# A change to a kernel

A Trainium2 kernel in raw Bass for eight cores. Each change is traced through the code before it is run; then its result is given, and at the end why.

## The inputs

From the reference program:

~~~python
D_MODEL = 1024
BATCH = 16
SEQ = 256
DEPTH = 1
DEC_BATCH = 2
DEC_SEQ = 1024
PAST_LEN = 512
GRID_W = 64
ML_HEADS = 4
ML_HEAD_DIM = D_MODEL // ML_HEADS
ML_WIDTH = ML_HEADS * ML_HEAD_DIM
DA_HEADS = 8
DA_HEAD_DIM = D_MODEL // (2 * DA_HEADS)
DA_V_DIM = 2 * DA_HEAD_DIM
DA_QK_WIDTH = 2 * DA_HEADS * DA_HEAD_DIM
DA_WIDTH = DA_HEADS * DA_V_DIM
D_FF = 2816
N_MOD = 9
N_GATE_COLS = 4 * ML_HEADS
CHUNK = 128
Q_BLOCK = 128
ROPE_BASE = 10000.0
EPS = 1e-6
IN_SIZES = (ML_WIDTH, ML_WIDTH, ML_WIDTH, ML_WIDTH, N_GATE_COLS,
            DA_QK_WIDTH, DA_QK_WIDTH, DA_WIDTH, D_MODEL, D_MODEL)
D_IN = 4 * ML_WIDTH + N_GATE_COLS + 2 * DA_QK_WIDTH + DA_WIDTH + 2 * D_MODEL
def setup_inputs(seed: int = 0) -> dict:
    key = jax.random.key(seed)
    ks = iter(jax.random.split(key, 48))
    nrm = lambda shape, s: jax.random.normal(next(ks), shape, jnp.float32) * s
    D, F = D_MODEL, D_FF
    i_b = nrm((DEPTH, 2, 1, ML_HEADS), 0.1)
    f_b = jnp.linspace(3.0, 6.0, ML_HEADS) + nrm((DEPTH, 2, 1, ML_HEADS), 0.1)
    return {
        'x_prompt': nrm((BATCH, SEQ, D), 1.0),
        'x_sample': nrm((DEC_BATCH, DEC_SEQ, D), 1.0),
        'c': nrm((DEC_BATCH, D), 1.0),
        'cache_k': nrm((DEC_BATCH, DEPTH, PAST_LEN, DA_HEADS, 2, DA_HEAD_DIM), 1.0),
        'cache_v': nrm((DEC_BATCH, DEPTH, PAST_LEN, DA_HEADS, DA_V_DIM), 1.0),
        'state_C': nrm((DEC_BATCH, DEPTH, 2, ML_HEADS, ML_HEAD_DIM, ML_HEAD_DIM), 0.05),
        'state_n': nrm((DEC_BATCH, DEPTH, 2, ML_HEADS, ML_HEAD_DIM), 0.1),
        'state_m': nrm((DEC_BATCH, DEPTH, 2, ML_HEADS), 1.0),
        'c_ctx': nrm((D,), 1.0),
        'w_ada': nrm((DEPTH, D, N_MOD * D), 0.5 * D ** -0.5),
        'b_ada': nrm((DEPTH, N_MOD * D), 0.02),
        'g_norm': 1.0 + nrm((DEPTH, 3, D), 0.05),
        'ffn1_w1': nrm((DEPTH, D, F), D ** -0.5),
        'ffn1_w3': nrm((DEPTH, D, F), D ** -0.5),
        'ffn1_w2': nrm((DEPTH, F, D), F ** -0.5),
        'ffn2_w1': nrm((DEPTH, D, F), D ** -0.5),
        'ffn2_w3': nrm((DEPTH, D, F), D ** -0.5),
        'ffn2_w2': nrm((DEPTH, F, D), F ** -0.5),
        'w_in': nrm((DEPTH, D, D_IN), D ** -0.5),
        'b_gate': jnp.concatenate([i_b, f_b], axis=2).reshape(DEPTH, N_GATE_COLS),
        'g_qn': 1.0 + nrm((DEPTH, DA_HEAD_DIM), 0.05),
        'g_kn': 1.0 + nrm((DEPTH, DA_HEAD_DIM), 0.05),
        'lam_q1': nrm((DEPTH, DA_HEAD_DIM), 0.1),
        'lam_k1': nrm((DEPTH, DA_HEAD_DIM), 0.1),
        'lam_q2': nrm((DEPTH, DA_HEAD_DIM), 0.1),
        'lam_k2': nrm((DEPTH, DA_HEAD_DIM), 0.1),
        'g_sub': 1.0 + nrm((DEPTH, DA_V_DIM), 0.05),
        'g_mh': 1.0 + nrm((DEPTH, ML_HEADS, ML_HEAD_DIM), 0.05),
        'w_br_m': nrm((DEPTH, ML_WIDTH, D), ML_WIDTH ** -0.5),
        'w_br_d': nrm((DEPTH, DA_WIDTH, D), DA_WIDTH ** -0.5),
        'w_out': nrm((DEPTH, D, D), D ** -0.5),
    }
~~~

## The kernel

This version passes the check below. Parts that the changes do not touch are left out, as marked.

~~~python
import math
from contextlib import ExitStack
import numpy as np
import concourse.bass as bass
import concourse.mybir as mybir
from concourse.bass_utils import run_bass_kernel_spmd
F32 = mybir.dt.float32
BF16 = mybir.dt.bfloat16
AF = mybir.ActivationFunctionType
ALU = mybir.AluOpType
AX = mybir.AxisListType
D = 1024
KC = 8
# ... lines 14 to 26 left out
CGS = (4, 4, 3, 4, 4, 3)
CG0 = (0, 4, 8, 11, 15, 19)
# ... lines 29 to 40 left out
    I, O = {}, {}
# ... lines 42 to 53 left out
        I[name] = nc.dram_tensor(name, list(shape), F32, kind="ExternalInput").ap()
# ... lines 55 to 60 left out
def allocate(nc, st):
    T = NS()
    def sb(name, shape, dt=F32, stack=st):
        return stack.enter_context(nc.sbuf_tensor(name, list(shape), dt))
    T.ps = [st.enter_context(nc.psum_tensor("ps%d" % i, [128, 512], F32)) for i in range(6)]
    T.pst = [st.enter_context(nc.psum_tensor("pst%d" % i, [128, 1024], BF16)) for i in range(2)]
    for nm in ("idf", "onesf"):
        T.__setattr__(nm, sb(nm, [128, 128]))
    T.idb = sb("idb", [128, 128], BF16)
    T.onesb = sb("onesb", [128, 128], BF16)
    T.mneg = [sb("mneg%d" % d, [128, 128], BF16) for d in range(2)]
    T.eps = sb("epst", [128, 1])
    T.ring = [sb("wring%d" % i, [128, 4096], BF16) for i in range(4)]
    T.stage = [sb("stage%d" % i, [128, D]) for i in range(2)]
    T.sqb = [sb("nm_sqb%d" % i, [128, 1024], BF16) for i in range(4)]
    T.rstd = [sb("nm_rstd%d" % i, [128, 512]) for i in range(2)]
    T.hh = sb("hh", [128, 3, KC, 512], BF16)
    T.x0 = sb("x0", [128, KC, 512])
    T.x1 = sb("x1", [128, KC, 256])
    T.silu_c = sb("silu_c", [128, 16], BF16)
    T.craw = sb("craw", [128, 16])
    T.bada = sb("bada", [128, 72])
    T.gnorm = sb("gnorm", [128, 24])
    T.mods = sb("mods", [128, 72, 2])
    T.modA = sb("modA", [128, 3, KC, 2])
    T.modB = sb("modB", [128, 3, KC, 2])
    T.modG = sb("modG", [128, 3, KC, 2])
    T.perm = sb("a_perm", [128, 128], BF16)
    T.blk = sb("a_blk", [128, 128], BF16)
    T.arena = sb("arena", [128, 106176 // 4])
    def at(off, shape, dt=F32, parts=128):
        n = math.prod(shape)
        w = n if dt == F32 else n // 2
        v = T.arena[0:parts, off // 4:off // 4 + w]
        if dt != F32:
            v = v.bitcast(dt)
        if len(shape) == 1:
            return v
        names = " ".join("abc"[:len(shape)])
        return v.rearrange("p (%s) -> p %s" % (names, names), **dict(zip("abc", shape)))
# ... lines 101 to 109 stand in the diff
    T.mh = [NS(), NS()]
    for B, qk, tk in zip(T.mh, (24576, 43008), (30720, 64000)):
# ... lines 112 to 116 left out
    T.nu = [at(49152 + 512 * i, [256], BF16, 64) for i in range(3)]
    T.colo = at(50688, [7, 64])
    T.colx = at(52480, [7, 64])
    T.Cb = [at(54272 + 1032 * d, [2, 258], BF16) for d in range(2)]
    T.ibc = [at(56336 + 512 * d, [256], BF16) for d in range(2)]
    T.qi = [at(57360 + 1024 * d, [2, 256], BF16) for d in range(2)]
    T.C0 = [at(59408 + 2048 * d, [2, 256]) for d in range(2)]
    T.gmh = at(63504, [8])
    T.n0 = at(63536, [16])
    T.gb = at(63600, [2], F32, 64)
    T.m0s = at(63608, [1], F32, 64)
    T.g1 = at(63616, [12], F32, 64)
    T.nn = at(63664, [32])
    T.r4 = at(63792, [3, 8])
    T.ss = at(63888, [2, 8])
    T.wg = at(64000, [6, KC, 64], BF16)
    T.gmu = at(70144, [1 + 2 * 768], F32, 64)
    T.FX = [at(76296 + 5120 * i, [512 + 768], F32, 64) for i in range(3)]
    T.FO = [at(91656 + 1536 * i, [128 + 256], F32, 64) for i in range(3)]
    T.CO = [at(96264 + 2048 * i, [128 + 256 + 128], F32, 64) for i in range(3)]
    T.WX, T.WO = T.FX[1], T.FX[2]
    T.Dm = [at(76288 + 4608 * i, [6, 384], BF16) for i in range(2)]
    T.kw = [at(85504 + 2048 * u, [2, 2, 256], BF16) for u in range(2)]
    T.sT = [at(89600 + 1536 * u, [2, 384], BF16) for u in range(3)]
    T.h = at(94208, [3, 512])
    T.hn = at(100352, [3, 512], BF16)
    T.junk = at(103424, [256], BF16)
    T.tf = T.rstd
    T.Co = [T.stage[i // 2][:, (i % 2) * 512:(i % 2 + 1) * 512] for i in range(4)]
    T.kcol = [at(104416 + 64 * i, [16]) for i in range(2)]
    T.lamt = at(104544, [4, 64])
    T.lsc = at(105568, [4])
    T.gat = at(105584, [3])
    T.lnq = at(105596, [1])
    T.ra = at(105600, [3, 8])
    T.ss2 = at(105696, [2, 8])
    T.sq = {"q0": T.sqb[0][:, 0:512], "k0": T.sqb[0][:, 512:1024], "k1": T.sqb[1][:, 0:512], "k2": T.sqb[1][:, 512:1024],
            "q1": T.sqb[2][:, 0:256]}
    T.xg = {"q1": T.sqb[2][:, 256:512], "k1": T.sqb[3][:, 0:512], "k2": T.sqb[3][:, 512:1024]}
    T.vst = [at(30816 + 2048 * i, [2, 256]) for i in range(2)]
    T.xraw = [at(34912 + 2048 * i, [512]) for i in range(2)]
    T.v2 = [at(off, [12, 2, 130], BF16) for off in (24576, 43008)]
    T.qT = [at(off, [NOWN], BF16) for off in (39008, 40544)]
    T.kT = [at(off, [1536], BF16) for off in (94688, 82144)]
    T.attT = at(12288, [KC, NOWN], BF16)
    T.Es = at(49248, [2, 12, 256], BF16)
    T.Ep = [at(61536 + 2048 * u, [2, 2, 256], BF16) for u in range(2)]
    T.ckT = at(65632, [8, 512], BF16)
    T.cv = at(73824, [4, 8, 130], BF16)
    T.kn = [at(85216 + 2048 * i, [512]) for i in range(2)]
    T.o = at(89312, [3, 256])
    T.t = [at(92384 + 1024 * i, [256]) for i in range(2)]
    T.ob = at(97760, [3, 256], BF16)
    T.rs = {"q0": at(99296, [512]), "k0": at(101344, [512]), "q1": at(103392, [256])}
    T.cos, T.sin = T.stage
    T.ta, T.tb = T.rstd
    T.mgw = [at(off, [4096], BF16) for off in (24576, 32768, 61440, 69632)]
    T.wow = [at(off, [4096], BF16) for off in (77824, 86016)]
    T.t2 = at(40960, [512])
    T.yT = at(43008, [KC, NOWN], BF16)
    T.sg = [at(55296 + 2048 * i, [512]) for i in range(2)]
    T.t1 = at(59392, [512])
    T.w2f = at(61120, [4 * NFF * 256], BF16)
    return T
def semaphores(nc, st):
    S = NS()
    for nm in (
        "pconst", "vconst",
        "ad_in", "ad_si", "ada", "mod0", "mod", "ad_mm", "ad_ev", "ad_tr", "ad_md",
        "nsq", "nss", "nrt", "nrx", "hh",
        "h1", "h3", "sil", "mul", "o", "res",
# ... lines 188 to 194 stand in the diff
        "g4", "sgm", "y", "wo", "x2",
        "yst",
        "ach", "vch", "pch",
    ):
# ... lines 199 to 204 stand in the diff
    S.mgw = many("mgw", 4)
    S.wow = many("wow", 2)
    S.nvs = many("nvs", 2)
    S.nks = many("nks", 2)
    S.cl = many("cl", 2)
    S.aw0 = many("aw0", 4)
    S.cst = many("cst", 4)
# ... lines 212 to 218 left out
    for cg in range(6):
# ... lines 220 to 229 left out
    for cg in range(6):
# ... lines 231 to 239 left out
def xpieces(T, g, own):
    if g == 0:
        return [(T.x0, 0, 512)]
    if g == 2:
        return [(T.x2, 0, 512)]
    return [(T.x1, 0, 256)] if own else [(T.x1, 0, 256), (T.x1b, 256, 256)]
# ... lines 246 to 267 left out
def core_tokens(h):
    D = lambda u: [("D", u, h, 0), ("D", u, h, 1)]
    ST = lambda u: [("ST", u, h, 0), ("ST", u, h, 1)]
    return ([("PF", h, 0)] + D(0) + [("S", 0, h), ("KT", 0, h), ("PF", h, 1)] + D(1) + [("S", 1, h), ("AV", 0, h), ("KT", 1, h)]
            + ST(0) + [("SQ", 0, h)] + D(2) + [("IB", h, 0), ("IB", h, 1), ("S", 2, h), ("AV", 1, h)] + ST(1)
            + [("SQ", 1, h), ("AV", 2, h)])
def weave(core, fills):
    out, k = [], 0
    for i, t in enumerate(core):
        while k * len(core) < (i + 1) * len(fills) and k < len(fills):
            out.append(fills[k])
            k += 1
        out.append(t)
# ... lines 281 to 287 stand in the diff
    out = [q[0], kk[0], q[1], ("MS", h, "q0"), kk[1], ("MS", h, "k0"), kk[2], ("MS", h, "q1"), ("KC", h), v[0], ("PM", h, "q1"), v[1],
           ("PM", h, "k1"), v[2], ("PM", h, "k2")]
    return [t for t in out if t]
# ... lines 291 to 298 left out
def mixer_order():
    F = lambda us: [("F",) + u for u in us]
    o = [("F", "o", c, g) for c in range(8) for g in range(2)]
    out = o[:8] + [("GPX",), ("GPO",)] + o[8:] + F(of_head(0, "qkv")) + F(of_head(1, "qk")) + [("GTX",), ("GTO",)] + F(of_head(0, "x"))
    q0, k0, _ = attn_fills(0)
    first = [("F", "av", 0, i) for i in range(6)] + q0 + k0
    rest = [F(of_head(1, "vx")), F(of_head(2, "qkvx")), F(of_head(3, "qkvx")), first]
    for h in range(4):
        core = core_tokens(h)
        if h:
# ... lines 309 to 318 stand in the diff
DTOK = [t for t in ORDER if t[0] in ("PF", "ST", "AV")]
# ... lines 320 to 325 stand in the diff
SQTOK = [[t for t in FILLS if t[0] in ("aq", "ak") and (t[2] == 0) == p] for p in (False, True)]
QKTOK = [t for t in ORDER if t[0] == "PM" or t[0] == "MS" and t[2] != "q1"]
PVTOK = [t for t in FILLS if t[0] == "av" and t[2] < 2]
# ... lines 329 to 332 left out
def qk_count(h, kind):
    return QKTOK.index(("PM" if kind in ("q1", "k1", "k2") else "MS", h, kind)) + 1
def fill_engine(u):
    if u[0] == "av":
# ... lines 337 to 343 left out
    if u[0] == "v":
        return "A"
# ... lines 346 to 358 stand in the diff
    if u[0] == "ak":
        return 512 * u[2], 512
# ... lines 361 to 377 left out
ADA_AT = {k: 3 + (k - 4) * 18 // 13 for k in range(4, 18)}
# ... lines 379 to 381 left out
        self.I, self.O = declare(nc)
        self.T = allocate(nc, st)
        self.S = semaphores(nc, st)
# ... lines 385 to 387 left out
def sp_program(k):
    nc, T, S, I, O = k.nc, k.T, k.S, k.I, k.O
    Y = nc.sync
    Y.dma_start(out=T.craw[:], in_=I["cv"]).then_inc(S.ad_in, 16)
    Y.dma_start(out=T.bada[:], in_=I["b_ada"]).then_inc(S.ad_in, 16)
    Y.dma_start(out=T.gnorm[:], in_=I["g_norm"]).then_inc(S.ad_in, 16)
    c0 = 0
    for g in range(3):
# ... lines 396 to 416 stand in the diff
            Y.dma_start(out=O["nm"][:, d, :], in_=T.g1[32 * d:32 * d + 8, 5:6]).then_inc(S.g_st, 16)
    for t in ORDER:
        if t[0] == "PF" and t[1] < 3:
            h, d = t[1], t[2]
            Y.wait_ge(S.xv, X_AT[t][1])
            Y.dma_start(out=T.C0[d][:], in_=I["sC"][d, h + 1].rearrange("(dc p) v -> p dc v", p=128)).then_inc(S.cl[d], 16)
        elif t[0] == "ST":
            u, h, d = t[1:]
            i = STTOK.index(t)
            e, n = X_AT[t]
# ... lines 427 to 433 stand in the diff
                Y.dma_start(out=T.cos[:], in_=I["rope"][0]).then_inc(S.a_rp, 16)
                Y.dma_start(out=T.sin[:], in_=I["rope"][1]).then_inc(S.a_rp, 16)
        elif t[0] == "F" and t[1] == "av" and t[3] < 2:
            p, u = t[2], t[3]
            Y.wait_ge(S.pv, FILL_AT[t[1:]][1])
            Y.dma_start(out=O["nv"][u * 256:(u + 1) * 256, p * 256:(p + 1) * 256].rearrange("(t p) c -> p t c", p=128),
                        in_=T.vst[u]).then_inc(S.nvs[u], 16)
        elif t[0] == "MS" and t[2] == "k0":
            h = t[1]
            Y.wait_ge(S.qk, qk_count(h, "k0"))
            Y.dma_start(out=O["nkT"][h], in_=T.kn[h % 2]).then_inc(S.nks[h % 2], 16)
    for oc in range(KC):
        Y.wait_ge(S.res, 48 + 2 * oc + 2)
        Y.dma_start(out=O["yT"][oc, :, 0:512], in_=T.x0[:, oc, :]).then_inc(S.yst, 16)
        Y.dma_start(out=O["yT"][oc, :, 512:768], in_=T.x1[:, oc, :]).then_inc(S.yst, 16)
    Y.wait_ge(S.yst, 16 * 16)
    for i in range(4):
        Y.wait_ge(S.cst[i], 64)
    Y.wait_ge(S.g_st, 48)
    for i in range(2):
        Y.wait_ge(S.nvs[i], 64)
        Y.wait_ge(S.nks[i], 64)
def pool_ffn_gate_load(k, run, src, cg, w):
    G, T, S = k.nc.gpsimd, k.T, k.S
    nc = 128 * CGS[cg]
    slot, _ = RING[(run, cg, w)]
    c0 = KC * 128 * CG0[cg]
    G.dma_start(out=T.ring[slot][:, 0:KC * nc], in_=src[:, c0:c0 + KC * nc]).then_inc(S.wr[slot], 16)
def pool_ada_load(k, b):
    G, T, S = k.nc.gpsimd, k.T, k.S
    if b >= 6:
        G.wait_ge(S.ad_mm, b - 5)
    G.dma_start(out=T.aw[b % 2][:].rearrange("p k n -> p (k n)"), in_=k.I["w_ada"][b]).then_inc(S.aw[b % 2], 16)
def pool_ffn1_loads(k):
    G, T, S, I = k.nc.gpsimd, k.T, k.S, k.I
    ada = 4
# ... lines 470 to 479 stand in the diff
            for q in range(4):
                if cg == 4:
                    G.wait_ge(S.o, 6 * (q + 1))
                G.dma_start(out=T.w2[:, q * 2816:(q + 1) * 2816], in_=I["f1w2"][cg // 4, q]).then_inc(S.w2[q], 16)
    while ada < 18:
        pool_ada_load(k, ada)
        ada += 1
def pool_ffn2_loads(k):
    G, T, S, I = k.nc.gpsimd, k.T, k.S, k.I
    for cg in range(6):
        if cg >= 2:
            G.wait_ge(S.h3, 66 + 2 * (CG0[cg - 2] + CGS[cg - 2]))
# ... lines 492 to 495 left out
        if cg == 1:
            G.wait_ge(S.x2, 16)
# ... lines 498 to 500 left out
    G, T, S = k.nc.gpsimd, k.T, k.S
# ... lines 502 to 506 left out
    G.dma_start(out=T.ring[slot][:], in_=k.I["w_ml"][b]).then_inc(S.wr[slot], 16)
def last_fill(b):
    return max(i for i, u in enumerate(FILLS) if block_of(u) == b)
def pool_mixer(k):
    nc, T, S, I = k.nc, k.T, k.S, k.I
    G = nc.gpsimd
    loads = {FILLS[last_fill(b - 4)]: b for b in range(4, 14)}
    for t in ORDER:
        kind = t[0]
        if kind == "F" and t[1:] == ("av", 0, 0):
            G.wait_ge(S.av, ATOK.index(("AV", 2, 2)) + 1)
            G.memset(T.v2[0][:, :, :, 128:130], 1.0).then_inc(S.a_one, 1)
        if kind == "TR" and t[1:] == (3, 1):
            G.wait_ge(S.xv, X_AT[t][1])
            G.wait_ge(S.av, 12)
# ... lines 522 to 524 left out
            G.dma_start(out=T.ckT.rearrange("p a b -> p (a b)"), in_=I["ckT"]).then_inc(S.a_ck, 16)
            G.dma_start(out=T.cv[:, :, :, 0:128].rearrange("p a b c -> p (a b) c"), in_=I["cvv"].rearrange("p (a c) -> p a c", c=128)).then_inc(S.a_ck, 16)
# ... lines 527 to 532 left out
        if kind == "F" and t[1] in ("aq", "ak") and t[3] == 0:
            part, h = t[1][1] + "0", t[2]
            G.wait_ge(S.pv, FILL_AT[t[1:]][1])
            if h:
                G.wait_ge(S.x, XTOK.index(("MS", h - 1, part)) + 1)
            x = T.xraw[part == "k0"]
            G.tensor_tensor(T.sq[part], x, x, ALU.mult).then_inc(S.sqp, 1)
        if kind == "MS" and t[2] == "k0":
            h = t[1]
            G.wait_ge(S.qk, qk_count(h, "k0"))
# ... lines 543 to 547 left out
def pool_program(k):
    nc, T, S, I = k.nc, k.T, k.S, k.I
    G, ch = nc.gpsimd, k.vp
# ... lines 551 to 558 left out
    for i, b in enumerate((0, 2, 1, 3)):
        G.dma_start(out=T.gT[:, b * 4096:(b + 1) * 4096], in_=I["w_ada"][b]).then_inc(S.aw0[i], 16)
        if i % 2:
# ... lines 562 to 573 stand in the diff
        G.memset(t[:, 0:128], 0.0)
    for t in T.CO:
        G.memset(t[:, 0:128], -3.0e38)
        inst = G.memset(t[:, 384:512], -3.0e38)
    inst.then_inc(S.g_pad, 1)
# ... lines 579 to 582 left out
        G.dma_start(out=T.ring[slot][:], in_=I["w_mg"][j]).then_inc(S.wr[slot], 16)
# ... lines 584 to 590 left out
        G.dma_start(out=T.mgw[j], in_=I["w_mg"][4 + j]).then_inc(S.mgw[j], 16)
    G.wait_ge(S.ob, 8)
    for og in range(2):
        G.dma_start(out=T.wow[og], in_=I["w_mg"][8 + og]).then_inc(S.wow[og], 16)
    pool_ffn2_loads(k)
def pe_norm(k, j, n):
# ... lines 597 to 601 left out
    if j == 3:
        E.wait_ge(S.ad_md, 14)
    for i in range(4):
        sqv = T.sqb[i][:].rearrange("p (c n) -> p c n", c=2)
        E.wait_ge(S.nsq, 4 * j + i + 1)
        E.matmul(ps[:, 0:n], T.onesb[:], sqv[:, 0, 0:n], start=(i == 0), stop=False)
        E.matmul(ps[:, 0:n], T.onesb[:], sqv[:, 1, 0:n], start=False, stop=(i == 3)).then_inc(S.nss, 1)
def pe_gate_products(k, i0, i1, before):
    T, S, E = k.T, k.S, k.nc.tensor
    for idx in range(i0, i1):
        fc, g = F1SEQ[idx]
        cg = max(c for c in range(6) if CG0[c] <= fc)
# ... lines 614 to 697 left out
def pe_ffn2(k):
    T, S, E = k.T, k.S, k.nc.tensor
    g3 = T.gT.rearrange("p (f n) -> p f n", f=NFF)
    for i, (fc, g) in enumerate(F2SEQ):
        idx = 66 + i
        cg = max(c for c in range(6) if CG0[c] <= fc)
        j = fc - CG0[cg]
        n = (512, 256)[g]
        if i in (0, 3):
            E.wait_ge(S.hh, 7 + i // 3)
        if i < 3:
            E.wait_ge(S.x2, 12 + 2 * i)
        else:
            E.wait_ge(S.mul, idx - 2)
# ... lines 712 to 722 left out
    for n in range(16):
# ... lines 724 to 733 left out
        for fc in range(NFF):
            if n < 2 and fc == NFF - 1:
                E.wait_ge(S.mul, 66 + 42 + g + 1)
# ... lines 737 to 742 stand in the diff
    if i >= 2:
        e, n = X_AT[XTOK[i - 2]]
        E.wait_ge(S.xa if e == "A" else S.xv, n)
# ... lines 746 to 749 left out
def pe_fill(k, u):
# ... lines 751 to 756 left out
    else:
        E.wait_ge(S.res, 48)
        E.wait_ge(S.hh, 4 + n)
# ... lines 760 to 765 left out
    elif u[0] in ("v", "av"):
        c0 = 256 if u[0] == "v" else (u[1] % 2) * 256
# ... lines 768 to 771 left out
    else:
        if u[0] == "o":
            c0 = (u[1] % 4) * 128
        elif u[0] in ("aq", "ak"):
            c0 = (u[1] % 2) * 256 + (128 if u[0] == "ak" else 0)
        else:
            c0 = u[2] * 128 + (256 * (u[1] % 2) if u[0] == "q" else 0)
# ... lines 779 to 782 left out
def pe_gates_others(k):
    T, S, E = k.T, k.S, k.nc.tensor
    E.wait_ge(S.hh, 6)
    E.wait_ge(S.g_wg, 16)
# ... lines 787 to 805 left out
def pe_rows_out(k, out, r, t0, n, stop):
    T, E = k.T, k.nc.tensor
    for i in range(3):
        inst = E.matmul(out, T.idb[0:64, r:r + 1].to_broadcast([64, 128]), T.nu[i][:, t0:t0 + n], start=(i == 0), stop=stop and i == 2)
# ... lines 810 to 816 stand in the diff
        if kind == "F":
            pe_fill(k, t[1:])
# ... lines 819 to 840 left out
        elif kind == "S":
# ... lines 842 to 846 left out
            if i >= 1:
                E.wait_ge(S.sd, i)
# ... lines 849 to 866 left out
            inst.then_inc(S.x, 1)
        elif kind == "ST":
# ... lines 869 to 875 stand in the diff
                for st in range(2):
                    w = T.kw[u][:, d, st, dc * 128:(dc + 1) * 128]
                    E.matmul(ps[:, dc * 256:(dc + 1) * 256], w, B.vo[:, 2 * u + st, :], start=(st == 0), stop=(st == 1))
                    inst = E.matmul(den[:, dc:dc + 1], w, one, start=(st == 0), stop=(st == 1))
            inst.then_inc(S.x, 1)
        elif kind == "PF":
# ... lines 882 to 888 stand in the diff
            for dc in range(2):
                for f in range(6):
                    w = B.kx[:, d, f, dc * 128:(dc + 1) * 128]
                    E.matmul(ps[:, dc * 256:(dc + 1) * 256], w, B.vx[:, f, :], start=(f == 0), stop=(f == 5))
                    inst = E.matmul(den[:, dc:dc + 1], w, one, start=(f == 0), stop=(f == 5))
            inst.then_inc(S.x, 1)
        elif kind == "AV":
# ... lines 896 to 902 stand in the diff
                E.wait_ge(S.tf, i)
                E.wait_ge(S.nb, i)
            if u == 2:
                E.wait_ge(S.xv, X_AT[("PF", h, 1)][1])
# ... lines 907 to 917 left out
            inst.then_inc(S.av, 1)
# ... lines 919 to 927 left out
        elif kind == "MS":
# ... lines 929 to 931 left out
            E.wait_ge(S.a_ck, 32)
            E.wait_ge(S.sqa if part == "q1" else S.sqp, sq_count(h, part))
            E.matmul(ps[:, 0:n], T.blk[:], T.sq[part], start=True, stop=True).then_inc(S.x, 1)
        elif kind == "PM":
# ... lines 936 to 938 left out
            E.wait_ge(S.a_ck, 32)
            E.wait_ge(S.pa, xg_count(h, part))
            E.matmul(ps[:, 0:n], T.perm[:], T.xg[part], start=True, stop=True).then_inc(S.x, 1)
        elif kind == "KC":
            h = t[1]
            ps = x_bank(k, t).bitcast(F32)
            E.wait_ge(S.sqa, sq_count(h, "k2"))
            for kt in range(8):
                inst = E.matmul(ps[:, 2 * kt:2 * kt + 2], T.sq["k1" if kt < 4 else "k2"][:, (kt % 4) * 128:(kt % 4 + 1) * 128],
                                T.blk[:, 0:128:64], start=True, stop=True)
            inst.then_inc(S.x, 1)
        elif kind == "SC":
            h, i = t[1:]
# ... lines 952 to 958 stand in the diff
            elif i == 2 or i == 4:
                E.wait_ge(S.qk, qk_count(h, "k1" if i == 2 else "k2"))
            if n == 6:
                E.wait_ge(S.a_ck, 64)
# ... lines 963 to 977 left out
        elif kind == "AO":
# ... lines 979 to 984 left out
            else:
                E.wait_ge(S.tf, len(ATOK))
                E.wait_ge(S.nb, len(ATOK))
                E.wait_ge(S.a_one, 3)
            E.wait_ge(S.pv, max(FILL_AT[f][1] for f in FILLS if f[0] == "av" and f[1] == p))
            if u < 2:
                E.wait_ge(S.vb, PVTOK.index(("av", p, u)) + 1)
# ... lines 992 to 1028 left out
def pe_merge(k):
    nc, T, S = k.nc, k.T, k.S
    E = nc.tensor
    for p in MERGE:
        kind, g, oc = p
        t0, n = ((0, 512), (512, 256))[g]
        og, c0 = oc // 4, (oc % 4) * 128
# ... lines 1036 to 1065 left out
def pe_program(k):
# ... lines 1067 to 1072 left out
    for i, b in enumerate((0, 2, 1, 3)):
# ... lines 1074 to 1080 left out
        if i % 2:
            inst.then_inc(S.ada, 1)
# ... lines 1083 to 1086 left out
def act_norm_squares(k, j, g, own, res=None):
    T, S, A = k.T, k.S, k.nc.scalar
    for i in range(4):
        sqv = T.sqb[i][:].rearrange("p (c n) -> p c n", c=2)
        if j:
            A.wait_ge(S.nss, 4 * (j - 1) + i + 1)
        if res is not None:
            A.wait_ge(S.x2, res + 2 * (i + 1))
# ... lines 1095 to 1100 stand in the diff
    A.wait_ge(S.nss, 4 * j + 4)
    if j >= 2:
        A.wait_ge(S.nrx, j - 1)
# ... lines 1104 to 1106 left out
def act_ada(k, b):
    T, S, A = k.T, k.S, k.nc.scalar
    A.wait_ge(S.ad_mm, b - 3)
    if b >= 6:
        A.wait_ge(S.ad_tr, b - 5)
    A.copy(T.arow[b % 2], T.pst[0][:].bitcast(F32)[0:2, 0:512]).then_inc(S.ad_ev, 1)
def act_silu(k, idx, n):
    T, S, A = k.T, k.S, k.nc.scalar
    A.wait_ge(S.h1, idx + 1)
    if idx >= 2:
        A.wait_ge(S.mul, idx - 1)
    A.activation(out=T.sil[idx % 2][:, 0:n], in_=T.ps[2 * (idx % 3)][:, 0:n], func=AF.Silu).then_inc(S.sil, 1)
def act_ffn1(k):
    T, S, A = k.T, k.S, k.nc.scalar
# ... lines 1121 to 1129 stand in the diff
            for b in range(4, 18):
                if ADA_AT[b] == fc:
                    act_ada(k, b)
def act_ffn2(k):
    for i, (fc, g) in enumerate(F2SEQ):
        act_silu(k, 66 + i, (512, 256)[g])
def act_fill(k, u):
# ... lines 1137 to 1143 left out
    if u[0] != "o" and u[1] >= 2:
        A.wait_ge(S.av, ATOK.index(("AV", 2, u[1] - 2)) + 1)
# ... lines 1146 to 1162 left out
def act_attn_unit(k, u, ps):
# ... lines 1164 to 1166 left out
    A.wait_ge(S.a_in, 32)
# ... lines 1168 to 1177 left out
def act_mixer(k):
    T, S, A = k.T, k.S, k.nc.scalar
    for t in ORDER:
# ... lines 1181 to 1196 left out
        elif kind == "GTX":
# ... lines 1198 to 1201 left out
            A.copy(T.colx[:].rearrange("p i r -> p (i r)"), T.pst[1][:].bitcast(F32)[:, 0:448]).then_inc(S.g_cx, 1)
        elif kind == "GTO":
            A.wait_ge(S.g_ao, 1)
            A.copy(T.WO[:, 0:256], T.CO[0][:, 128:384]).then_inc(S.g_wo, 1)
# ... lines 1206 to 1208 left out
            A.copy(T.WO[:, 768:896], T.g1[:, 3:4].to_broadcast([64, 128])).then_inc(S.g_wo, 1)
            A.wait_ge(S.g_to, 1)
            A.copy(T.colo[:].rearrange("p i r -> p (i r)"), T.pst[0][:].bitcast(F32)[:, 0:448]).then_inc(S.g_co, 1)
            A.wait_ge(S.g_co, 1)
            A.wait_ge(S.g_cx, 1)
        elif kind == "D":
# ... lines 1215 to 1217 left out
            A.wait_ge(S.x, XTOK.index(t) + 1)
            if h >= 2:
                A.wait_ge(S.sd, STOK.index(("S", u, h - 2)) + 1)
            A.activation(out=T.Dm[h % 2][:, 2 * u + d, 0:256], in_=ps[:, 0:256], func=AF.Exp, bias=T.colo[:, d, r:r + 1])
            A.activation(out=T.Dm[h % 2][:, 2 * u + d, 256:384], in_=ps[:, 256:384], func=AF.Exp, bias=T.colo[:, 1 - d, r:r + 1]).then_inc(S.xa, 1)
        elif kind == "IB":
            h, d = t[1:]
            ps = T.pst[XTOK.index(t) % 2][:].bitcast(F32)
            r = row(2, h, d)
            A.wait_ge(S.x, XTOK.index(t) + 1)
            if h:
                A.wait_ge(S.qi, 2 * (h - 1) + d + 1)
# ... lines 1230 to 1236 stand in the diff
        elif kind == "AV":
            u, h = t[1:]
            i = ATOK.index(t)
# ... lines 1240 to 1244 left out
        elif kind == "SQ":
            u, h = t[1:]
            A.wait_ge(S.nb, ATOK.index(("AV", u, h)) + 1)
# ... lines 1248 to 1258 left out
        elif kind == "MS":
            h, part = t[1:]
            n = T.sq[part].shape[-1]
            A.wait_ge(S.x, XTOK.index(t) + 1)
            if h:
                A.wait_ge(S.qk, qk_count(h - 1, part))
            A.activation(out=T.rs[part], in_=T.pst[XTOK.index(t) % 2][:].bitcast(F32)[:, 0:n], func=AF.Ln, scale=1.0 / 64.0,
                         bias=T.eps[:, 0:1]).then_inc(S.xa, 1)
            A.wait_ge(S.xa, X_AT[t][1])
# ... lines 1268 to 1271 left out
        elif kind == "KC":
            h = t[1]
            A.wait_ge(S.x, XTOK.index(t) + 1)
            A.activation(out=T.kcol[h % 2], in_=T.pst[XTOK.index(t) % 2][:].bitcast(F32)[:, 0:16], func=AF.Ln, scale=1.0 / 64.0,
                         bias=T.eps[:, 0:1]).then_inc(S.xa, 1)
# ... lines 1277 to 1547 left out
def dve_mixer(k):
    T, S, V, ch = k.T, k.S, k.nc.vector, k.vv
    den = T.ps[5]
# ... lines 1551 to 1559 left out
    V.tensor_reduce(T.lsc[:, 0:2], T.lamt[:, 0:4:2, :], AX.X, ALU.add).then_inc(S.a_lam, 1)
    for t in ORDER:
# ... lines 1562 to 1577 left out
        elif kind == "S":
# ... lines 1579 to 1581 left out
            V.wait_ge(S.xa, X_AT[("D", u, h, 1)][1])
            if h:
                V.wait_ge(S.av, ATOK.index(("AV", u, h - 1)) + 1)
# ... lines 1585 to 1589 left out
            inst.then_inc(S.sd, 1)
        elif kind == "KT":
            u, h = t[1:]
            ps = T.pst[XTOK.index(t) % 2][:]
            V.wait_ge(S.x, XTOK.index(t) + 1)
            if h:
                V.wait_ge(S.x, XTOK.index(("ST", u, h - 1, 1)) + 1)
            for d in range(2):
                r = row(u, h, d)
# ... lines 1599 to 1609 stand in the diff
            V.wait_ge(S.cl[d], 16 * (h + 1))
            if h:
                V.wait_ge(S.av, ATOK.index(("AV", 2, h - 1)) + 1)
# ... lines 1613 to 1615 left out
            V.scalar_tensor_tensor(out=T.Cb[d][:, :, 256], in0=T.n0[:, c:c + 2], scalar=dec, in1=den[:, 0:2],
                                   op0=ALU.mult, op1=ALU.add).then_inc(S.dn, 1)
            V.scalar_tensor_tensor(out=T.Cb[d][:, :, 0:256], in0=T.C0[d][:], scalar=dec,
                                   in1=T.pst[XTOK.index(t) % 2][:].bitcast(F32).rearrange("p (c v) -> p c v", c=2),
                                   op0=ALU.mult, op1=ALU.add).then_inc(S.xv, 1)
        elif kind == "IB":
            h, d = t[1:]
            e, n = X_AT[t]
            V.wait_ge(S.xa, n)
            if h:
                V.wait_ge(S.av, ATOK.index(("AV", 2, h - 1)) + 1)
# ... lines 1627 to 1629 left out
        elif kind == "AV":
            u, h = t[1:]
            i = ATOK.index(t)
            V.wait_ge(S.av, i + 1)
            em = T.colo[:, 2:4, :].rearrange("p t (d r) -> p d t r", d=2)[:, :, :, 4 * u + h]
            r4 = T.r4[:, u, 4:8].rearrange("p (d t) -> p d t", d=2)
            t4 = T.r4[:, u, 0:4].rearrange("p (d t) -> p d t", d=2)
            dv = den[:, 0:4].rearrange("p (d t) -> p d t", d=2)
# ... lines 1638 to 1644 stand in the diff
            if h:
                V.wait_ge(S.hn, h)
# ... lines 1647 to 1651 left out
        elif kind == "HN":
            h = t[1]
            V.wait_ge(S.hr, h + 1)
            if h:
                V.wait_ge(S.x, XTOK.index(("TR", h - 1, 1)) + 1)
# ... lines 1657 to 1660 left out
        elif kind == "TR":
            h, dc = t[1:]
            V.wait_ge(S.x, XTOK.index(t) + 1)
            V.wait_ge(S.pa, max(FILL_AT[f][1] for f in FILLS if f[0] == "o"))
            c = 2 * h + dc
            V.scalar_tensor_tensor(out=T.hmT[:, c, :], in0=T.pst[XTOK.index(t) % 2][:, 0:768], scalar=T.gmh[:, c:c + 1],
                                   in1=T.sgoT[:, c, :], op0=ALU.mult, op1=ALU.mult).then_inc(S.xv, 1)
# ... lines 1668 to 1685 left out
        elif kind == "PM":
            h, part = t[1:]
            n = T.xg[part].shape[-1]
            c0 = 512 if part == "k2" else 0
# ... lines 1690 to 1836 left out
def attention_constants():
    perm = np.zeros((128, 128), np.float32)
# ... lines 1839 to 1842 left out
    blk = np.kron(np.eye(2, dtype=np.float32), np.ones((64, 64), np.float32))
    return np.ascontiguousarray(np.concatenate([perm, blk], axis=1))
def blocks(w, widths):
    out, c0 = [], 0
# ... lines 1847 to 1850 left out
def mixer_weights(w, b):
# ... lines 1852 to 1858 left out
    wg = np.zeros((128, 3, 2, KC, 64), np.float32)
# ... lines 1860 to 1875 left out
def make_in_maps(inp):
    f = lambda a: np.ascontiguousarray(np.asarray(a, dtype=np.float32))
    xp, xs = f(inp["x_prompt"]), f(inp["x_sample"])
    shared = dict(
# ... lines 1880 to 1887 left out
        g_att=np.ascontiguousarray(np.stack([np.tile(f(inp["g_qn"][0]), 2), np.tile(f(inp["g_kn"][0]), 2), f(inp["g_sub"][0])], axis=1)),
        aconst=attention_constants(),
        lamv=f(np.stack([inp["lam_q1"][0], inp["lam_k1"][0], inp["lam_q2"][0], inp["lam_k2"][0]])),
# ... lines 1891 to 1921 left out
def kernel(**inputs):
# ... lines 1923 to 1933 left out
    nn = np.zeros((16, 1, 2, 4, 256), np.float32)
# ... lines 1935 to 1947 left out
~~~

## The check

Each version is built for the chip and then run in the instruction-level simulator with its race detector on. The run must end, and the outputs must be finite and agree with the reference within bounds. A version can fail by a data race, a semaphore race, a deadlock, NaN or inf, wrong values, a read of memory that it has not written, or a refusal by the build. The simulator fills memory that was never written with NaN and refuses most reads of bytes that still belong to an earlier tile. The race detector takes semaphore waits and drains, with what follows from them, as order. Queue order serves between TensorE's matmuls and transposes, except in the row-tile case below; on another engine it does not order a compute instruction's write after an earlier compute instruction's read, whatever the distance. It also counts as data races, when nothing orders them, two engines on one PSUM bank and 32-partition quadrant, reads included; two matmuls from different row tiles of one tiling mode into one bank and quadrant; and two Pool instructions in which different Q7 cores both read or both write the same 16 partitions, the cores being counted from each operand's start partition. A wait on an engine's compute instruction covers its earlier compute instructions. Most reads of SBUF or PSUM bytes last written under another tensor's name are refused, padding included.

## Change 1, to the kernel above

~~~diff
--- before.py
+++ after.py
@@ -101,9 +101,9 @@
     T.gT = at(0, [NFF * 768], BF16)
     T.sil = [at(33792 + 2048 * i, [512]) for i in range(2)]
     T.w2 = at(37888, [NFF * 512], BF16)
-    T.x1b = at(60416, [KC, 256])
-    T.x2 = at(68608, [KC, 512])
-    T.aw = [at(84992 + 8192 * i, [KC, 512], BF16) for i in range(2)]
+    T.aw = [at(60416 + 8192 * i, [KC, 512], BF16) for i in range(2)]
+    T.x1b = at(76800, [KC, 256])
+    T.x2 = at(84992, [KC, 512])
     T.arow = [t[0:2, 0:512] for t in T.stage]
     T.hmT = at(0, [KC, NOWN], BF16)
     T.sgoT = at(12288, [KC, NOWN], BF16)
@@ -188,7 +188,7 @@
         "g_in", "g_wg", "g_pad", "g_nb", "gp", "g_ex", "g_ax", "g_wx", "g_lo", "g_ao", "g_wo", "g_nu", "g_tx", "g_to", "g_cx", "g_co",
         "g_st",
         "pj", "pa", "pv",
-        "x", "xa", "xv", "dn", "s", "sd",
+        "x", "xa", "xv", "dn", "dna", "s", "sd",
         "qi",
         "av", "rr", "tf", "nb", "hr", "hn",
         "a_in", "a_rp", "a_ck", "a_one", "a_lam", "a_lame", "sqa", "sqp", "sa", "sr", "rs", "qk", "kb", "vb", "sc", "ex", "ao", "od", "ar", "ob",
@@ -199,6 +199,7 @@
         S.__setattr__(nm, st.enter_context(nc.semaphore(nm)))
     many = lambda nm, n: [st.enter_context(nc.semaphore("%s%d" % (nm, i))) for i in range(n)]
     S.xld = many("xld", 3)
+    S.xldb = many("xldb", 1)[0]
     S.aw = many("awl", 2)
     S.wr = many("wr", 4)
     S.w2 = many("w2d", 4)
@@ -281,7 +282,7 @@
     return out + fills[k:]
 def attn_fills(h):
     return ([("F", "aq", h, g) for g in range(2)], [("F", "ak", h, g) for g in range(3)],
-            [("F", "av", (h + 1) // 2, i) for i in ((0, 1, 2) if h % 2 else (3, 4, 5)) if h < 7 and h > 0])
+            [("F", "av", (h + 1) // 2, i) for i in {1: (3, 4), 2: (5,), 0: (), 7: ()}.get(h, (0, 1, 2) if h % 2 else (3, 4, 5))])
 def attn_stream(h):
     q, kk, v = attn_fills(h)
     v = v + [None] * 3
@@ -309,10 +310,19 @@
             core = core[:3] + [("HN", h - 1)] + core[3:6] + [("TR", h - 1, 0)] + core[6:8] + [("TR", h - 1, 1)] + core[8:]
         out += weave(core, rest[h])
         out.append(("SQ", 2, h))
-    out += [("HN", 3), ("TR", 3, 0), ("TR", 3, 1)] + [t for t in attn_stream(0) if t[0] != "F"]
+    v = [("F", "av", 1, i) for i in range(3)]
+    out += [("HN", 3), v[0], v[1], ("TR", 3, 0), ("TR", 3, 1), ("MS", 0, "q0"), ("MS", 0, "k0"), v[2], ("MS", 0, "q1"), ("KC", 0),
+            ("PM", 0, "q1"), ("PM", 0, "k1"), ("PM", 0, "k2")]
     for h in range(8):
         out += weave(attn_core(h), attn_stream(h + 1) if h < 7 else [])
     return out + [("SA", 2, 7), ("HA", 7), ("TA", 7)]
+def counted(tokens, engine):
+    n, out = {"A": 0, "V": 0}, {}
+    for t in tokens:
+        e = engine(t)
+        n[e] += 1
+        out[t] = (e, n[e])
+    return out
 ORDER = mixer_order()
 FILLS = [t[1:] for t in ORDER if t[0] == "F"]
 XTOK = [t for t in ORDER if t[0] in ("D", "IB", "KT", "PF", "ST", "TR", "MS", "PM", "KC", "TA")]
@@ -320,6 +330,7 @@
 STOK = [t for t in ORDER if t[0] == "S"]
 ATOK = [t for t in ORDER if t[0] == "AV"]
 STTOK = [t for t in ORDER if t[0] == "ST"]
+DN_AT = counted(DTOK, lambda t: "A" if t[0] == "ST" else "V")
 SCTOK = [t for t in ORDER if t[0] == "SC"]
 AOTOK = [t for t in ORDER if t[0] == "AO"]
 MSTOK = [t for t in ORDER if t[0] == "MS"]
@@ -346,13 +357,6 @@
     return "A" if u[2] % 2 else "V"
 def x_engine(t):
     return "A" if t[0] in ("D", "IB", "ST", "MS", "KC") else "V"
-def counted(tokens, engine):
-    n, out = {"A": 0, "V": 0}, {}
-    for t in tokens:
-        e = engine(t)
-        n[e] += 1
-        out[t] = (e, n[e])
-    return out
 FILL_AT = counted(FILLS, fill_engine)
 X_AT = counted(XTOK, x_engine)
 def unit_tokens(u):
@@ -396,21 +400,20 @@
         if g == 1:
             Y.wait_ge(S.aw0[3], 16)
         for x, o, n in xpieces(T, g, False):
-            Y.dma_start(out=x[:].rearrange("p k n -> p (k n)"), in_=I["xT"][:, c0:c0 + KC * n]).then_inc(S.xld[g], 16)
+            Y.dma_start(out=x[:].rearrange("p k n -> p (k n)"), in_=I["xT"][:, c0:c0 + KC * n]).then_inc(S.xldb if o else S.xld[g], 16)
             c0 += KC * n
-    Y.wait_ge(S.hh, 6)
-    Y.wait_ge(S.ad_md, 14)
-    Y.wait_ge(S.g_pad, 1)
+    Y.dma_start(out=T.gat, in_=I["g_att"]).then_inc(S.a_in, 16)
+    Y.dma_start(out=T.lamt.rearrange("p a b -> p (a b)"), in_=I["lamv"].rearrange("a b -> (a b)").partition_broadcast(128)).then_inc(S.a_in, 16)
+    Y.wait_ge(S.ad_mm, 14)
     Y.dma_start(out=T.gb[:], in_=I["b_gate"]).then_inc(S.g_in, 16)
     with nc.allow_non_contiguous_dma(reason="tiny state_m load"):
         Y.dma_start(out=T.m0s[:], in_=I["sm"]).then_inc(S.g_in, 16)
     Y.dma_start(out=T.gmu[:], in_=I["mu"]).then_inc(S.g_in, 16)
     Y.dma_start(out=T.gmh[:], in_=I["g_mh"]).then_inc(S.g_in, 16)
     Y.dma_start(out=T.n0[:], in_=I["sn"]).then_inc(S.g_in, 16)
+    Y.wait_ge(S.o, 48)
     for d in range(2):
         Y.dma_start(out=T.C0[d][:], in_=I["sC"][d, 0].rearrange("(dc p) v -> p dc v", p=128)).then_inc(S.cl[d], 16)
-    Y.dma_start(out=T.gat, in_=I["g_att"]).then_inc(S.a_in, 16)
-    Y.dma_start(out=T.lamt.rearrange("p a b -> p (a b)"), in_=I["lamv"].rearrange("a b -> (a b)").partition_broadcast(128)).then_inc(S.a_in, 16)
     Y.wait_ge(S.g_ao, 1)
     with nc.allow_non_contiguous_dma(reason="tiny state_m store"):
         for d in range(2):
@@ -427,7 +430,7 @@
             Y.wait_ge(S.xa, n)
             Y.dma_start(out=O["nC"][u, d, h].rearrange("(dc p) v -> p dc v", p=128), in_=T.Co[i % 4].rearrange("p (c v) -> p c v", c=2)).then_inc(S.cst[i % 4], 16)
             if t == STTOK[-1]:
-                Y.wait_ge(S.dn, DTOK.index(t) + 1)
+                Y.wait_ge(S.dna, DN_AT[t][1])
                 Y.dma_start(out=O["nnT"], in_=T.nn[:]).then_inc(S.g_st, 16)
                 for j in range(4):
                     Y.wait_ge(S.cst[j], 64)
@@ -470,10 +473,13 @@
     for cg in range(6):
         if cg >= 2:
             G.wait_ge(S.h3, 3 * (CG0[cg - 2] + CGS[cg - 2]))
+        if cg == 1:
+            G.wait_ge(S.xldb, 16)
+            G.wait_ge(S.xld[2], 16)
         if cg:
             pool_ffn_gate_load(k, "ffn1", I["f1w1"], cg, 0)
             pool_ffn_gate_load(k, "ffn1", I["f1w3"], cg, 1)
-        while ada < 18 and ADA_AT[ada] < CG0[cg] + CGS[cg]:
+        while cg and ada < 18 and ADA_AT[ada] < CG0[cg] + CGS[cg]:
             pool_ada_load(k, ada)
             ada += 1
         if cg == 1 or cg == 4:
@@ -562,12 +568,14 @@
             pool_ffn_gate_load(k, "ffn1", (I["f1w1"], I["f1w3"])[i // 2], 0, i // 2)
     pool_ffn1_loads(k)
     for b in range(4):
+        if b == 2:
+            G.wait_ge(S.ad_mm, 14)
+            G.dma_start(out=T.wg.rearrange("p a b c -> p (a b c)"), in_=I["w_gate"]).then_inc(S.g_wg, 16)
         pool_ml_load(k, b)
+    G.dma_start(out=T.perm[:], in_=I["aconst"][:, 0:128]).then_inc(S.a_ck, 16)
+    G.dma_start(out=T.blk[:], in_=I["aconst"][:, 128:256]).then_inc(S.a_ck, 16)
     G.wait_ge(S.hh, 6)
     G.wait_ge(S.ad_md, 14)
-    G.dma_start(out=T.perm[:], in_=I["aconst"][:, 0:128]).then_inc(S.a_ck, 16)
-    G.dma_start(out=T.blk[:], in_=I["aconst"][:, 128:256]).then_inc(S.a_ck, 16)
-    G.dma_start(out=T.wg.rearrange("p a b c -> p (a b c)"), in_=I["w_gate"]).then_inc(S.g_wg, 16)
     for t in T.FX:
         G.memset(t[:, 0:512], 0.0)
     for t in T.FO:
@@ -737,6 +745,12 @@
             inst = E.matmul(T.ps[n % 6][:, 0:w], wv[:, fc, (oc % 2) * 128:(oc % 2 + 1) * 128],
                             g3[:, fc, g * 512:g * 512 + w], start=(fc == 0), stop=(fc == NFF - 1))
         inst.then_inc(S.o, 1)
+def den_bank(k, t):
+    i = DTOK.index(t)
+    if i:
+        e, n = DN_AT[DTOK[i - 1]]
+        k.nc.tensor.wait_ge(k.S.dna if e == "A" else k.S.dn, n)
+    return k.T.ps[5]
 def x_bank(k, t):
     T, S, E = k.T, k.S, k.nc.tensor
     i = XTOK.index(t)
@@ -810,7 +824,6 @@
     return inst
 def pe_mixer(k):
     T, S, E = k.T, k.S, k.nc.tensor
-    den = T.ps[5]
     one = T.onesb[:, 0:1]
     for t in ORDER:
         kind = t[0]
@@ -869,7 +882,7 @@
             u, h, d = t[1:]
             ps = x_bank(k, t).bitcast(F32)
             B = T.mh[h % 2]
-            E.wait_ge(S.dn, DTOK.index(t))
+            den = den_bank(k, t)
             E.wait_ge(S.xv, X_AT[("KT", u, h)][1])
             E.wait_ge(S.pa, max(FILL_AT[f][1] for f in of_head(h, "v")))
             for dc in range(2):
@@ -882,7 +895,7 @@
             h, d = t[1:]
             ps = x_bank(k, t).bitcast(F32)
             B = T.mh[h % 2]
-            E.wait_ge(S.dn, DTOK.index(t))
+            den = den_bank(k, t)
             if d == 0:
                 for eng, sem in (("A", S.pa), ("V", S.pv)):
                     E.wait_ge(sem, max(FILL_AT[f][1] for f in of_head(h, "x") if FILL_AT[f][0] == eng))
@@ -896,7 +909,7 @@
             u, h = t[1:]
             i = ATOK.index(t)
             B = T.mh[h % 2]
-            E.wait_ge(S.dn, DTOK.index(t))
+            den = den_bank(k, t)
             E.wait_ge(S.sd, STOK.index(("S", u, h)) + 1)
             E.wait_ge(S.pa, max(FILL_AT[f][1] for f in of_head(h, "v")))
             if i:
@@ -952,7 +965,8 @@
             n = SCTOK.index(t)
             if n == 0:
                 E.wait_ge(S.sd, len(STOK))
-                E.wait_ge(S.dn, len(DTOK))
+                E.wait_ge(S.dna, DN_AT[STTOK[-1]][1])
+                E.wait_ge(S.dn, DN_AT[ATOK[-1]][1])
             if i == 0:
                 E.wait_ge(S.qk, qk_count(h, "q0"))
                 E.wait_ge(S.kb, h + 1)
@@ -1095,6 +1109,16 @@
         for x, o, w in xpieces(T, g, own):
             inst = A.activation(out=sqv[:, :, o:o + w], in_=x[:, 2 * i:2 * i + 2, :], func=AF.Square)
         inst.then_inc(S.nsq, 1)
+def act_norm_landed(k, g):
+    T, S, A = k.T, k.S, k.nc.scalar
+    A.wait_ge(S.nss, 4 * g)
+    pieces = xpieces(T, g, False)
+    for p, (x, o, w) in enumerate(pieces):
+        A.wait_ge(S.xldb if p else S.xld[g], 16)
+        for i in range(4):
+            inst = A.activation(out=T.sqb[i][:].rearrange("p (c n) -> p c n", c=2)[:, :, o:o + w], in_=x[:, 2 * i:2 * i + 2, :], func=AF.Square)
+            if p == len(pieces) - 1:
+                inst.then_inc(S.nsq, 1)
 def act_norm_root(k, j, n):
     T, S, A = k.T, k.S, k.nc.scalar
     ps = T.pst[j % 2][:].bitcast(F32)
@@ -1121,9 +1145,7 @@
     for idx, (fc, g) in enumerate(F1SEQ):
         act_silu(k, idx, 512)
         if idx in (1, 4):
-            n = (idx + 2) // 3
-            A.wait_ge(S.xld[n], (16, 32, 16)[n])
-            act_norm_squares(k, n, n, False)
+            act_norm_landed(k, (idx + 2) // 3)
         if idx in (2, 5):
             act_norm_root(k, (idx + 1) // 3, 512)
         if g == 2:
@@ -1230,7 +1252,10 @@
             A.activation(out=T.ibc[d][:], in_=ps[:, 0:256], func=AF.Exp, bias=T.colo[:, 6, r:r + 1]).then_inc(S.xa, 1)
         elif kind == "ST":
             i = STTOK.index(t)
+            u, h, d = t[1:]
             A.wait_ge(S.x, XTOK.index(t) + 1)
+            c = ((u * 2 + d) * 4 + h) * 2
+            A.copy(T.nn[:, c:c + 2], T.ps[5][:, 0:2]).then_inc(S.dna, 1)
             if i >= 4:
                 A.wait_ge(S.cst[i % 4], 16 * (i // 4))
             A.copy(T.Co[i % 4], T.pst[XTOK.index(t) % 2][:].bitcast(F32)).then_inc(S.xa, 1)
@@ -1599,11 +1624,6 @@
                 for st in range(2):
                     inst = V.tensor_scalar(T.kw[u][:, d, st, :], ps[:, st * 256:(st + 1) * 256], T.colo[:, 4 + st, r:r + 1], None, ALU.mult)
             inst.then_inc(S.xv, 1)
-        elif kind == "ST":
-            u, h, d = t[1:]
-            V.wait_ge(S.x, XTOK.index(t) + 1)
-            c = ((u * 2 + d) * 4 + h) * 2
-            V.tensor_copy(T.nn[:, c:c + 2], den[:, 0:2]).then_inc(S.dn, 1)
         elif kind == "PF":
             h, d = t[1:]
             V.wait_ge(S.x, XTOK.index(t) + 1)
@@ -1638,7 +1658,7 @@
             ch.inc(V.tensor_tensor(t4, dv, em, ALU.max))
             ch.wait()
             V.scalar_tensor_tensor(out=t4, in0=dv, scalar=-1.0, in1=t4, op0=ALU.mult, op1=ALU.max).then_inc(S.dn, 1)
-            V.wait_ge(S.dn, DTOK.index(t) + 1)
+            V.wait_ge(S.dn, DN_AT[t][1])
             V.reciprocal(T.r4[:, u, 4:8], T.r4[:, u, 0:4]).then_inc(S.rr, 1)
             V.wait_ge(S.rr, i + 1)
             V.wait_ge(S.tf, i + 1)
~~~

### Trace

1. The diff in order.
- Arena: `aw` moves to 60416..76800, `x1b` to 76800..84992, `x2` to 84992..101376.
- Semaphores `dna` and `xldb` are added.
- `attn_fills`: heads 1 and 2 get av units (3,4) and (5). `mixer_order` puts ("av",1,0..2) around `TR` of head 3 and spells out head 0's MS/KC/PM.
- `counted` moves up; `DN_AT` is added.
- SP: x1b signals `xldb`; gat/lamt load early; gate loads wait `ad_mm` 14, C0 waits `o` 48; waits on `hh`, `ad_md`, `g_pad` go. The nn store waits `dna`.
- Pool: waits `xldb`, `xld[2]` at cg 1; no ada load at cg 0; w_gate before ml block 2; perm/blk before the hh wait.
- PE: `den_bank`. ACT: `act_norm_landed`, and the nn copy from ps[5]. DVE: the ST branch goes; the AV wait is renumbered.

2. Arena. `aw` holds 2 × 8192 bytes, x1b 8·256·4 = 8192, x2 16384, so the three ranges are disjoint. w2 ends at 37888 + 22528 = 60416, where aw starts. Under aw now lie the C0 tail (60416..63504), gmh..ss (63504..64000), wg (64000..70144), gmu (70144..76292) and FX[0]'s first 504 bytes. Under x1b and x2 lie FX, FO and CO.

3. May the gate loads overwrite aw? SP does `Y.wait_ge(S.ad_mm, 14)`. `act_ada` waits `ad_mm` b-3, which for b = 17 is 14, so 14 means that PE finished the last block. The prior DMA writes of aw precede those reads. Pool has the same wait at `b == 2`, ahead of the wg load. C0 also touches w2's tail, and `Y.wait_ge(S.o, 48)` covers it: the second w2 load waits `6*(q+1)` up to 24, so each pass gives 24 and FFN1 gives 48. These overwrites are ordered.

4. May the pads overwrite x1b and x2? Pool still waits `hh` 6 and `ad_md` 14 before the memsets. hh 6 is the mixer norm of the third group, after the last use of x1b and x2; the earlier layout gave x2's bytes to FX under the same wait.

5. gat and lamt now load first, into 104544..105596. CO ends at 102408 and x2 at 101376; kcol, rs and ra there are attention-time. Readers wait `a_in` 32, which is exactly these two loads. Closed.

6. SP no longer waits `g_pad`. Did a consumer lean on g_in to imply g_pad? The targets of SP's gate and C0 loads end at 76292 and FX starts at 76296, so these loads need no pad. The gate code that reads FX/FO/CO, and whichever engine waits on `g_pad` there, is left out. This stays an unseen risk; no printed line shows a reader without the wait.

7. x landing. For g = 1 the pieces are (x1,0) on `xld[1]` and (x1b,256) on `xldb`. `act_norm_landed(1)` waits nss 4, so group 0's matmuls have left all four sqb. It waits 16, squares four left halves, waits xldb 16, squares four right halves, each with an nsq increment. The count goes 4 to 8, as pe_norm's `4*j+i+1` wants. The left half precedes its increment on the same engine, and a wait covers earlier ones. For g = 2 the one piece at p = 0 increments, reaching 12.

8. Pool at cg 1. SP's x loads wait only `aw0[3]`, a DMA that Pool issued before `pool_ffn1_loads`, so no cycle. ADA_AT gives 4:3, 5:4, 6:5, 7:7, 8:8. At cg 1 blocks 4 to 7 load. Block 6 waits ad_mm 1 (block 4, fc 3, ring cg 0 loaded); block 7 waits ad_mm 2 (block 5, fc 4, ring cg 1 loaded first). PE merely waits for aw at fc 3. The wait for 14 before ml block 2 follows all 14 loads and all w2 loads, so PE can reach it. Nothing hangs there.

9. perm and blk are tensors of their own, loaded once; they are still the first two increments of `a_ck`, ahead of ckT and cv in Pool's program. The 32 threshold keeps its meaning.

10. Units. For p = 1: 0,1,2 in the mixer, 3,4 at h = 1, 5 at h = 2; for p = 2 and 3 the default halves remain; h = 0 and 7 are empty. Each of 24 units appears once. PVTOK keeps its order (1,0),(1,1). Spelled-out MS/KC/PM match `attn_stream(0)`. av 0 and 1 share one weight block (`(u[1] % 2) * 256`), already in the ring for p = 0, and its last fill is still (1,5).

11. v2[1] at 43008..49248 overlays mh[1]'s qk and nu[0]'s first 96 bytes, now written earlier. Is head 3 done? The av units count on `pv`, DVE's semaphore. DVE in AV(2,3) executes `V.wait_ge(S.av, i + 1)` = 12 before HN 3 and so before av(1,0). PE's 12th av follows all D, IB, KT and AV reads. The `vb` copy of units 0 and 1 comes after their vst fill and inherits that order; its lines and the vst reuse waits are left out, but each vst user keeps its sequence. Pool's TR(3,1) branch, guarded by av 12, now comes later than the fill. AO still waits `a_one` 3, `pv` and `vb`.

12. den. Was ps[5] always read by DVE? ST's reader is now ACT: after `S.x` it copies `ps[5][:, 0:2]` and bumps `dna`. First D tokens: PF(0,0) no wait; PF(0,1) waits dn 1; AV(0,0) waits dn 2; ST(0,0,0) waits dn 3; ST(0,0,1) waits dna 1; AV(1,0) waits dna 2. Every PE write thus follows the previous reader, which inherits the earlier ones, so ACT and DVE are never on the bank together: DVE's AV has its last den read on the instruction that bumps dn. The Trainium skill's bank × quadrant rule, reads included, is met. The last token, AV(2,3), has DN_AT 12 + 8 = 20; SC waits dna 16 and dn 20.

13. Removing DVE's ST branch drops a wait on x. kw reuse has its own `V.wait_ge(S.x, ...("ST", u, h - 1, 1) + 1)` in KT. nn's ACT write precedes the store, which waits dna 16. A copy from PSUM to fp32 SBUF is legal on ScalarE.

14. `counted` is defined before `DN_AT` and `FILL_AT`; STTOK precedes DN_AT. New names `xldb0` and `dna` clash with none printed.

15. The riskiest new access is ACT's read of ps[5], closed by `den_bank`'s wait on the previous token's semaphore. Next is the earlier v2[1] fill, closed by DVE's wait on av 12. What remains is a hidden reader that relied on SP's `g_pad` wait, or a hidden wait on old dn counts. The forecast is a pass.

Verdict before the run: it passes the check (chance of passing: 77 in 100).

### Result

The version passed the check. It also gave the right result on a Trainium2 chip.

## Why change 1 passed

A near version failed with a semaphore race:

~~~text
SemaphoreRace: Activation (I-8912) waits for semaphore $186 xld1 >= 16, which can be met by SP (I-48) (incremented it to 16) and also by SP (I-49) (incremented it to 32): on hardware the wait may pass after either.
~~~

From that version to this one:

~~~diff
--- before.py
+++ after.py
@@ -200,4 +200,5 @@
     many = lambda nm, n: [st.enter_context(nc.semaphore("%s%d" % (nm, i))) for i in range(n)]
     S.xld = many("xld", 3)
+    S.xldb = many("xldb", 1)[0]
     S.aw = many("awl", 2)
     S.wr = many("wr", 4)
@@ -400,5 +401,5 @@
             Y.wait_ge(S.aw0[3], 16)
         for x, o, n in xpieces(T, g, False):
-            Y.dma_start(out=x[:].rearrange("p k n -> p (k n)"), in_=I["xT"][:, c0:c0 + KC * n]).then_inc(S.xld[g], 16)
+            Y.dma_start(out=x[:].rearrange("p k n -> p (k n)"), in_=I["xT"][:, c0:c0 + KC * n]).then_inc(S.xldb if o else S.xld[g], 16)
             c0 += KC * n
     Y.dma_start(out=T.gat, in_=I["g_att"]).then_inc(S.a_in, 16)
@@ -474,5 +475,5 @@
             G.wait_ge(S.h3, 3 * (CG0[cg - 2] + CGS[cg - 2]))
         if cg == 1:
-            G.wait_ge(S.xld[1], 32)
+            G.wait_ge(S.xldb, 16)
             G.wait_ge(S.xld[2], 16)
         if cg:
@@ -1114,5 +1115,5 @@
     pieces = xpieces(T, g, False)
     for p, (x, o, w) in enumerate(pieces):
-        A.wait_ge(S.xld[g], 16 * (p + 1))
+        A.wait_ge(S.xldb if p else S.xld[g], 16)
         for i in range(4):
             inst = A.activation(out=T.sqb[i][:].rearrange("p (c n) -> p c n", c=2)[:, :, o:o + w], in_=x[:, 2 * i:2 * i + 2, :], func=AF.Square)
~~~

The change squares group 1's halves separately, so ACT now waits for the left half of the tokens while the right half's DMA may be in flight. SP issues both loads back to back with no wait between them. In the near version both incremented `S.xld[g]`, and ACT waited `16 * (p + 1)`. The message says that `xld1 >= 16` can be met by SP I-48 or by SP I-49; in SP's program only the `x1` and `x1b` loads increment it, in that order.

The rule comes from the message and the Trainium skill's DMA page. Up to 16 engines each add their own increment, so two DMAs in flight on one semaphore can fill a count of 16 before the first has landed. ACT could then square bytes of `x1` that are not there yet.

Here `.then_inc(S.xldb if o else S.xld[g], 16)` gives the piece at offset 256 its own semaphore, and `A.wait_ge(S.xldb if p else S.xld[g], 16)` waits for each piece by its own full count. `xldb` has one producer, so Pool's `G.wait_ge(S.xldb, 16)` is also met by one DMA alone. The earlier kernel could share the semaphore because ACT waited only for the total, `(16, 32, 16)[n]`. The near version was not run on a chip.

The trace in hindsight. The forecast was right. Step 7 decided it: it walked both pieces through their own semaphores and recounted `nsq` from 4 to 8, but it did not ask why a second semaphore was needed, which is the risk the near run shows. Step 6 left the `g_pad` readers open, and step 11 left open the `vb` and vst lines, because those are left out; step 15 carried hidden waits on the old `dn` counts. The pass settles these for the checker, and the chip run gave the right result.

To carry over. When a change starts consuming one of several DMAs that share a semaphore before all have landed, check for each wait below the total that every increment it does not count is ordered after that wait or after the increments it counts.
